# A change to a kernel

A Trainium2 kernel in raw Bass. Each change is traced through the code before it is run; then its result is given, and at the end why.

## The inputs

From the reference program:

~~~python
D_MODEL = 1024
BATCH = 1
SEQ = 256
DEPTH = 1
CHUNK = 64
MIX_WIDTH = D_MODEL
CONV_WIDTH = MIX_WIDTH // 2
CONV_KSIZE = 31
RW_WIDTH = MIX_WIDTH - CONV_WIDTH
RW_HEAD_DIM = 64
RW_HEADS = RW_WIDTH // RW_HEAD_DIM
LORA_W = 64
LORA_A = 64
LORA_G = 128
RW_PROJ = 3 * RW_WIDTH + LORA_W + LORA_A + LORA_G
IN_PROJ = 2 * CONV_WIDTH + RW_PROJ
PEER_HEADS = 8
PEER_NKEYS = 128
PEER_TOPK = 16
PEER_QDIM = 256
PEER_N_EXPERTS = PEER_NKEYS * PEER_NKEYS
PEER_TOKEN_BLOCK = 128
ALPHA = (2.0 * DEPTH) ** 0.25
BETA = (8.0 * DEPTH) ** -0.25
LN_EPS = 1e-5
GN_EPS = 64e-5
MEM_LEN = 256
HEAD_DIM = 64
EPS = 1e-6
CONV_CH = D_MODEL // 4
MOBA_WIDTH = D_MODEL // 2
N_MOBA_HEADS = MOBA_WIDTH // HEAD_DIM
GLA_WIDTH = D_MODEL // 4
N_GLA_HEADS = 4
GLA_DV = GLA_WIDTH // N_GLA_HEADS
GLA_DK = GLA_DV // 2
GLA_KEY_WIDTH = N_GLA_HEADS * GLA_DK
GLA_GATE_RANK = 16
GLA_GATE_NORMALIZER = 16.0
GLA_CHUNK = 64
MOBA_BLOCK = 256
MOBA_TOPK = 3
MOBA_QCHUNK = 32
CONV_K = 3
N_XATTN_HEADS = 4
def setup_inputs(seed=0):
    out = dict(first_inputs(seed))
    for name, value in second_inputs(seed + 1).items():
        if name != "x":
            out[name + "_2"] = value
    return out
def setup_inputs(seed=0):
    import zlib
    import numpy as np
    out = dict(_drawn_inputs(seed))
    spreads = {}
    factors = {'cond_b': 3.762,
     'conv_b': 6.8,
     'conv_ln_g': 8.0,
     'conv_ln_b': 8.0,
     'rw_w2': 8.0,
     'rw_a0': 8.0,
     'rw_kk': 8.0,
     'rw_ka': 7.241,
     'rw_rk': 3.635,
     'rw_lnx_g': 8.0,
     'rw_lnx_b': 8.0,
     'sc_conv_b_2': 6.086,
     'gla_b_gate_2': 8.0,
     'gla_norm_g_2': 3.992,
     'norm_xattn_g_2': 8.0,
     'norm_mem_g_2': 7.272,
     'ffn_conv_b_2': 23.459,
     'norm_ffn_g_2': 8.0}
    for name, (base, spread) in spreads.items():
        noise = np.random.default_rng([zlib.crc32(name.encode()), seed]).standard_normal(out[name].shape)
        drawn = base * np.exp(spread * noise) if base else spread * noise
        out[name] = __import__('jax').numpy.asarray(drawn.astype(out[name].dtype))
    for name, factor in factors.items():
        out[name] = (out[name] * factor).astype(out[name].dtype)
    return out
~~~

## The kernel

This version passes the check below. Parts that the changes do not touch are left out, as marked.

~~~python
from contextlib import ExitStack
import math
import concourse.bass as bass
from concourse import mybir
F32 = mybir.dt.float32
U32 = mybir.dt.uint32
F32R = mybir.dt.float32r
ALU = mybir.AluOpType
ACT = mybir.ActivationFunctionType
AX = mybir.AxisListType.X
P = 128
SEQ = 256
# ... lines 13 to 15 left out
CHUNK = 64
# ... lines 17 to 21 left out
NHEAD = 8
HD = 64
NKEYS = 128
PEER_H = 8
TOPK = 16
# ... lines 27 to 29 left out
LOWEST = -3.0e38
FF = 2752
FF_PAIRS = -(-FF // P)
PROJ = ("gqk", "v1", "q0", "ch", "q1", "k0", "k1", "v0", "gv", "go", "cc", "cb")
SLOTS = 4
SLOT = 4096
BANKS = 8
PARAM_LOADS = 37
LAST = SEQ // P * PEER_H - 1
V_ON_DVE = 4
WARM = 5
RW_ORDER = (6, 2, 3, 0, 1, 4, 5)
SPLIT_IN = (("in_conv", 3), ("in_conv", 0), ("in_conv", 1), ("in_rw", 6), ("in_rw", 2), ("in_rw", 3))
MOD_ORDER = (2, 0, 3, 1, 4, 5, 6, 7, 8, 9, 10, 11)
MOD_BESIDE = {2: 4, 4: 5, 8: 6, 16: 7}
LEVELS = (2, 4, 8, 16, 32)
TAPS_BESIDE = {2: 2, 4: 3, 8: 3}
PAIR_HEADS = ((0, 2), (1, 3), (4, 6), (5, 7))
PLACE = {h: 2 * p + i for p, two in enumerate(PAIR_HEADS) for i, h in enumerate(two)}
# ... lines 49 to 54 stand in the diff
    return [(("mod", b), "dve" if b < 4 else "act")]
JOBS = [(("c_T",), "act")]
for _b in (2, 0):
    JOBS += part_jobs(_b) + modulation_jobs(_b)
JOBS += part_jobs(3)
JOBS += [(("x_T", t, 0), "act") for t in range(NT)]
JOBS += modulation_jobs(3) + part_jobs(1) + modulation_jobs(1) + [(("x_T", t, 1), "act") for t in range(NT)]
JOBS += [(("in_conv", 2), "act"), (("params",), "act")] + [(("in_conv", i), "dve" if i < 2 else "act") for i in (3, 0, 1)]
JOBS += [(("in_rw", i), "dve") for i in RW_ORDER[:2]]
JOBS += [((n, i), "act") for n in ("lora_w", "lora_a") for i in range(2)]
JOBS += [(("in_rw", 3), "dve")] + [(("lora_g", i), "act") for i in range(2)]
JOBS += [(("in_rw", 0), "dve"), (("kk_sq",), "act"), (("in_rw", 1), "dve")] + [(("kk_n", j), "dve") for j in range(NPAIR)]
JOBS += [(("in_rw", i), "dve") for i in (4, 5)]
JOBS += [(("rw_T", n, t), "act") for n in ("kkd", "kend", "bend") for t in range(NT)]
JOBS += [(("pair", 0, p), "dve") for p in range(len(PAIR_HEADS))]
JOBS += [(("bonus", i), "dve") for i in range(2)] + [(("rw_T", "v", t), "act") for t in range(NT)]
JOBS += [(("pair", 1, p), "dve") for p in range(len(PAIR_HEADS))]
for _t in range(NT):
    JOBS += [(("mv", _t), "act"), (("inv_T", _t), "act"), (("inv_move", _t), "act")]
# ... lines 74 to 98 left out
JOBS += [(("query", 4), "act"), (("query", 5), "act"), (("scores", 4), "act")]
JOBS += [(("query", 6), "act"), (("scores", 5), "act"), (("query", 7), "act"), (("scores", 6), "act"), (("scores", 7), "act")]
# ... lines 101 to 129 left out
def assign_banks():
    bank_of, before = {}, {}
    job_in, kept, turn = [None] * BANKS, set(), 0
    for job, _ in JOBS:
# ... lines 134 to 145 left out
        if job in bank_of:
            kept.remove(bank_of[job])
            continue
        ahead = BEGINS_AHEAD.get(job, [])
        for j in ahead + [job]:
# ... lines 151 to 157 left out
            if j in ahead:
                kept.add(b)
# ... lines 160 to 172 left out
for _tile in RAW_TILES:
    RAW_AT.append((COLS, sum(n for _, n in _tile)))
# ... lines 175 to 177 left out
def weight_blocks():
    blocks = [(("cond", 2), 0, ("modp", 2)), (("cond", 0), 1, ("modp", 0)), (("cond", 3), 2, ("modp", 3)),
# ... lines 180 to 186 left out
              (("held", "keys"), 2, ("scores", 7)), (("wq", 0), 1, ("query", 1, 1)),
# ... lines 188 to 198 left out
def block_kernel(nc, A, out):
    ctx = ExitStack()
    with ctx:
        sems, counts = {}, {}
        def sem(name):
            if name not in sems:
                sems[name] = ctx.enter_context(nc.semaphore(name))
            return sems[name]
# ... lines 207 to 210 left out
        emptied = {"act": sem("emptied_by_act"), "dve": sem("emptied_by_dve"), "dots": sem("u_free"), "conv": sem("conv_ready")}
# ... lines 212 to 217 left out
        for t in range(NT):
            turn["h2_P", t] = ("dots", (t + 1) * PEER_H * TOPK)
# ... lines 220 to 226 left out
        def was_emptied(eng, *name):
            by, n = turn[name]
            eng.wait_ge(emptied[by], n)
# ... lines 230 to 248 left out
        iota = sb("iota", [P, TOPK])
# ... lines 250 to 255 left out
        st = sb("st", [P, 64])
# ... lines 257 to 261 left out
        arena = sb("arena", [P, ARENA])
# ... lines 263 to 309 left out
        chunk_decay = st[:, 32:48].rearrange("p (a b) -> p a b", b=NCH)
# ... lines 311 to 316 left out
        keysT = ring[:, 2, 0:2 * PEER_H * P].rearrange("p (a b) -> p a b", b=P)
        q_of = ring[:, 2, 2 * PEER_H * P:2 * PEER_H * P + 4 * SEQ].rearrange("p (a b c) -> p a b c", a=2, b=2)
        memx = ring[:, 2, 0:NT * D].rearrange("p (a b) -> p a b", b=D)
        memT = ring[:, 2, NT * D:].rearrange("p (a b) -> p a b", b=SEQ)
        s12 = at(0, NT * PEER_H + 1, 2 * NKEYS)
# ... lines 322 to 326 left out
        TK = 23808
        tk = at(TK, 2, NKEYS)
        cand = at(TK + 256, TOPK, TOPK)
        hit = at(TK + 512, 2, TOPK, TOPK)
        SM = 22784
        best = at(SM, 2, TOPK)
        best_i = at(SM + 32, 2 * TOPK).bitcast(U32).rearrange("p (a b) -> p a b", b=TOPK)
        best_f = at(SM + 64, 2, TOPK)
        sc = at(SM + 96, TOPK)
        sc_i = at(SM + 112, TOPK).bitcast(U32)
        half_i = at(SM + 128, 2 * TOPK).bitcast(U32).rearrange("p (a b) -> p a b", b=TOPK)
        half_f = at(SM + 160, 2, TOPK)
        picked = at(SM + 192, 2, TOPK)
        gate_e = at(SM + 224, TOPK)
# ... lines 341 to 344 left out
        stage = at(SM + 864, 2 * TOPK).bitcast(U32).rearrange("p (a b) -> p a b", b=TOPK)
        experts = at(SM + 304, (NT * PEER_H + 1) * TOPK).bitcast(U32)
        gates = at(SM + 592, (NT * PEER_H + 1) * TOPK)
# ... lines 348 to 377 left out
        top, total = at(28128, NHEAD, NT), at(28144, NHEAD, NT)
# ... lines 379 to 435 left out
        for name, s, _ in BLOCKS:
# ... lines 437 to 451 left out
        def loaded(eng, *name):
            s, n, _ = place[name]
# ... lines 454 to 468 left out
        def _(sp):
# ... lines 470 to 472 left out
            for name, s, free_after in BLOCKS:
# ... lines 474 to 481 left out
                if name == ("w_lr",):
                    sp.wait_ge(sem("v_in_7"), 2 * NT * PEER_H * 16)
# ... lines 484 to 490 left out
        def _(pool):
# ... lines 492 to 516 left out
            for e in range(2):
                h = slice(HD * e, HD * e + HD)
# ... lines 519 to 534 left out
            for e in range(2):
                own = slice(CHUNK * e, CHUNK * e + CHUNK)
# ... lines 537 to 545 left out
            for i, back in enumerate((0, -P, 0)):
                v = alibi[:, i * P:(i + 1) * P]
                step(g.iota(v, pattern=[[1, P]], base=back, channel_multiplier=-1, allow_small_or_imprecise_dtypes=True))
# ... lines 549 to 551 left out
            step(g.iota(iota[:, :], pattern=[[1, TOPK]], base=0, channel_multiplier=0, allow_small_or_imprecise_dtypes=True))
# ... lines 553 to 558 left out
            def add_taps(n):
                for k in range(tap["k"], tap["k"] + n):
                    pool.wait_ge(sem("tap_ready"), k)
                    signal(g.tensor_tensor(conv[:, 2:4, :], conv[:, 2:4, :], taps(k), ALU.add), sem("taps_added"))
# ... lines 563 to 565 left out
            for i, b in enumerate(LEVELS):
                for t in range(NT):
# ... lines 568 to 571 left out
                    signal(g.tensor_tensor(off_t[:, i % 2, t, :, :], pairs[:, t, :, 0, :],
                                           level[:, i + 1, :].unsqueeze(1).to_broadcast([P, NHEAD, CHUNK]), ALU.mult),
# ... lines 574 to 576 left out
            def copy_rows(n):
                pool.wait_ge(sem("experts_ready"), n + 1)
                g.tensor_copy(stage[:, n % 2, :], experts[:, n * TOPK:(n + 1) * TOPK]).then_inc(sem("staged"), 1)
            def gather(n):
                pool.wait_ge(sem("staged"), n + 1)
                for r in range(2):
                    left = (2 * n + r - 1) * 8
                    for j in range(8):
# ... lines 585 to 587 left out
                        g.indirect_dma_start(u_rows[:, j, :], None, A["peer_u"], bass.IndirectOffsetOnAxis(ap=row, axis=0)
                                             ).then_inc(sem(f"u_in_{j}"), 16)
                    for j in range(8):
# ... lines 591 to 593 left out
                        g.indirect_dma_start(v_rows[:, j, :], None, A["peer_v"], bass.IndirectOffsetOnAxis(ap=row, axis=0)
                                             ).then_inc(sem(f"v_in_{j}"), 16)
                        if (r, j) == (1, 3) and n < LAST:
                            copy_rows(n + 1)
            copy_rows(0)
            for n in range(LAST + 1):
                gather(n)
        @block.tensor
        def _(pe):
# ... lines 603 to 671 left out
            def split_in(kind, i):
# ... lines 673 to 676 left out
                for e in range(2):
                    f = slice(e * P, (e + 1) * P)
# ... lines 679 to 741 left out
            low_rank("lora_w", slice(0, 64), 0, 12)
            low_rank("lora_a", slice(64, P), 0, 12)
            in_rw(3)
            low_rank("lora_g", slice(0, P), 512, 13)
# ... lines 746 to 753 left out
            for j in range(NPAIR):
                b, rows = begin("kk_n", j), slice(32 * j, 32 * j + 32)
# ... lines 756 to 761 left out
            half_of = lambda n: slice(CHUNK * n, CHUNK * n + CHUNK)
# ... lines 763 to 854 left out
            def state_in(*chunks):
                banks = {c: begin("psi", c) for c in chunks}
                for h in range(NHEAD):
                    out_ = half_of(h % 2), slice(HD * (h // 2), HD * (h // 2) + HD)
                    ch = slice(h * HD, (h + 1) * HD)
# ... lines 860 to 921 left out
            for t in range(NT):
# ... lines 923 to 926 left out
                for c in range(max(2 * t, 1), 2 * t + 2):
                    src = psi[:, 0, :, :] if c == 1 else state[:, c - 2, :, :]
                    half = CHUNK * (c % 2)
# ... lines 930 to 976 left out
            def scores(h, *t):
# ... lines 978 to 1151 left out
            for j in range(NPAIR):
                b = begin("att_o", j)
                for e in range(2):
                    i, ch = 2 * j + e, slice(HD * e, HD * e + HD)
                    was_emptied(pe, "att_T", i)
                    vh = slice(HD * i, HD * i + HD)
# ... lines 1158 to 1162 left out
            def mixed_out(t, i, between=None):
                lo = low("w_out_2", i).rearrange("p (k n) -> p k n", n=512)
                pe.wait_ge(sem(f"out2_split_{i}"), 1)
                b, tok = (early if between else begin)("out2", t, i), slice(t * P, (t + 1) * P)
                for k in (2, 3, 4, 5, 6, 7, 0, 1):
# ... lines 1168 to 1171 left out
                    elif k == 0:
                        pe.wait_ge(sem("y2_split"), 2)
                        if between:
                            between()
# ... lines 1176 to 1187 left out
            def mem_scores(t):
                was_emptied(pe, "xq", t)
                two = [begin("xs", t, e) for e in range(2)]
                for j in range(2):
                    for e in range(2):
                        ch = slice(HD * e, HD * e + HD)
# ... lines 1194 to 1248 left out
            def down(kt, t, i):
                n = min(P, FF - kt * P)
                w = low("down", kt // 4)[0:n, (kt % 4) * D:(kt % 4 + 1) * D]
                tok, half = slice(t * P, (t + 1) * P), slice(i * 512, i * 512 + 512)
                return products(acc[t, i], (hi_ff[0:n, kt, tok], lo_ff[0:n, kt, tok]), (hi_down[0:n, down_part(kt), half], w[:, half]),
# ... lines 1254 to 1268 left out
        def _(act):
# ... lines 1270 to 1283 left out
            def std(t, e, scale=1.0):
                n_std["n"] += 1
                act.wait_ge(sem("var_ready"), n_std["n"])
                signal(fn(st[:, 4 + t:5 + t], st[:, 2 * t + 1:2 * t + 2], ACT.Sqrt, bias=eps[:, e:e + 1], scale=scale),
# ... lines 1288 to 1292 left out
            for e, tile in enumerate(RAW_TILES):
                at_ = 0
                for name, n in tile:
# ... lines 1296 to 1306 left out
                    else:
                        flat = A[name]
                        while len(flat.shape) > 1:
                            flat = flat.rearrange("a b -> (a b)") if len(flat.shape) == 2 else flat.rearrange("a b c -> (a b) c")
                        loads.setdefault(e, []).append((raw[at_:at_ + n, e, :], flat.rearrange("(a b) -> a b", b=P)))
# ... lines 1312 to 1328 left out
            for i in range(2):
                for t in range(NT):
                    k, tok = slice(4 * i, 4 * i + 4), slice(t * P, (t + 1) * P)
# ... lines 1332 to 1485 left out
            def query(h, *t):
                tok, n = (slice(t[0] * P, t[0] * P + P), P) if t else (slice(0, SEQ), SEQ)
                if h >= 2:
                    computed(act, "scores", h - 2, *(t if h < 6 and t else (NT - 1,) if h < 6 else ()))
# ... lines 1490 to 1492 left out
            def scores(h, *t):
                if t:
                    computed(act, "scores", h, *t)
                    empty(fn(s12[:, h + PEER_H * t[0], :], bank("scores", h, *t)[:, 0:2 * NKEYS], ACT.Copy), "scores", h, *t)
                else:
                    take(s12[:, h:h + PEER_H + 1:PEER_H, :], "scores", h)
            def soft(heads):
                act.wait_ge(sem("best_ready"), heads)
                fn(gate_e, sc, ACT.Exp, bias=st[:, 50:51], accum_out=st[:, 51:52]).then_inc(sem("soft_ready"), 1)
            def gate_diagonals(n, r):
                act.wait_ge(sem("gates_ready"), n + 1)
                act.nop(nofuse=True)
                act.drain()
                for j in range(8):
                    fn(gate_diag[:, j, :], ident[:, :], ACT.Copy, scale=gates[:, bass.ds(n * TOPK + (8 * r + j), 1)])
            def activate(n, between=None):
                for r in range(2):
                    act.wait_ge(sem("u_free"), n * 16 + 8 * (r + 1))
                    fn(gz[:, r, :], z[:, r, :], ACT.Gelu).then_inc(sem("gelu_ready"), 1)
                    act.drain()
                    if not isinstance(n, int) or n * 2 + r > 1:
                        act.wait_ge(sem("v_free"), n * 16 + 8 * (r - 1))
                    first = V_ON_DVE if isinstance(n, int) and (n, r) == (LAST, 1) else 0
# ... lines 1516 to 1519 left out
                    if not (isinstance(n, int) and n == LAST):
# ... lines 1521 to 1525 left out
                    if between:
                        between(r)
            def queries_beside_0(r):
                query(4 + r)
                if r:
                    scores(4)
            def queries_beside_1(r):
                if r == 0:
                    query(6)
                    scores(5)
                    query(7)
                    scores(6)
                    scores(7)
            input_T(0)
            std(1, 0)
            for what, h in FIRST_SCORES:
                query(h, 0) if what == "query" else scores(h, 0)
                if (what, h) == ("query", 1):
                    soft(1)
                elif (what, h) == ("scores", 1):
                    std(1, 0)
            input_T(1)
            for what, h in FIRST_SCORES:
                query(h, 1) if what == "query" else scores(h, 1)
# ... lines 1550 to 1570 left out
            for t in range(NT):
                if t:
                    for tm in range(NT):
                        std(tm, 2, 1.0 / D)
                    activate(t * PEER_H, memory)
                with act.Fori(2 if t == 0 else t * PEER_H + 1, PEER_H if t == 0 else LAST) as n:
                    activate(n)
            activate(LAST)
# ... lines 1579 to 1590 left out
            def high_h(name, t):
                for i in range(2):
                    k, tok = slice(4 * i, 4 * i + 4), slice(t * P, (t + 1) * P)
# ... lines 1594 to 1629 left out
            for h in range(NHEAD):
                for t in range(NT):
                    p = sc2[:, h, 0:P] if t == 0 else sc2[:, h, P:3 * P]
                    ins = fn(p, p, ACT.Exp, bias=top[:, h, t:t + 1], accum_out=total[:, h, t:t + 1])
# ... lines 1634 to 1643 left out
            def mixed_high(n):
                act.wait_ge(sem("mix2_ready"), n)
                k = (slice(6, 8), slice(0, 2))[n - 1]
# ... lines 1647 to 1675 left out
            def mem_exp(t):
                act.wait_ge(sem("xs_max_ready"), t + 1)
                for e in range(2):
                    for j in range(2):
                        h = 2 * j + e
                        ins = fn(xs[:, h, t, :], bank("xs", t, e)[:, j * SEQ:(j + 1) * SEQ], ACT.Exp, bias=top[:, h, t:t + 1],
# ... lines 1682 to 1752 left out
        def _(dve):
# ... lines 1754 to 1761 left out
            def rstd(t):
                n_std["n"] += 1
                dve.wait_ge(sem("std_ready"), n_std["n"])
                step(v.reciprocal(st[:, 6 + t:7 + t], st[:, 4 + t:5 + t]))
# ... lines 1766 to 1771 left out
            def statistics(src, t, i):
                bn = st[:, 8 + 12 * t:20 + 12 * t].rearrange("p (a b) -> p a b", b=6)
                step(v.bn_stats(bn[:, i, :], src[:, i * 512:(i + 1) * 512]))
            def mean_and_variance(t):
                signal(v.bn_aggr(st[:, 2 * t:2 * t + 2], st[:, 8 + 12 * t:20 + 12 * t]), sem("var_ready"))
            def centred(dst, src, t):
                return v.tensor_scalar(dst, src, st[:, 2 * t:2 * t + 1], st[:, 6 + t:7 + t], ALU.subtract, ALU.mult)
            def mean_square(junk, src, t):
                signal(v.scalar_tensor_tensor(out=junk, in0=src, scalar=1.0, in1=src, op0=ALU.mult, op1=ALU.mult,
                                              accum_out=st[:, 2 * t + 1:2 * t + 2]), sem("var_ready"))
            def mod_bias(i):
# ... lines 1783 to 1786 left out
                empty(v.scalar_tensor_tensor(out=mod_sum, in0=cond_b, scalar=ident[:, i:i + 1], in1=bank("modp", i), op0=ALU.mult,
                                             op1=ALU.add), "modp", i)
# ... lines 1789 to 1798 left out
            for i in range(2):
                half = slice(i * 512, i * 512 + 512)
                computed(dve, "mod", 2 + i)
                for t in range(NT):
                    ins = v.scalar_tensor_tensor(out=xn[:, t, half], in0=bank("mod", 2 + i), scalar=1.0, in1=xn[:, t, half],
                                                 op0=ALU.add, op1=ALU.mult)
# ... lines 1805 to 1808 left out
                for t in range(NT):
                    ins = v.tensor_tensor(xn[:, t, half], xn[:, t, half], bank("mod", i), ALU.add)
# ... lines 1811 to 1813 left out
            for n, (i, t) in enumerate((i, t) for i in range(2) for t in range(NT)):
                k, tok = slice(4 * i, 4 * i + 4), slice(t * P, (t + 1) * P)
                dve.wait_ge(sem("h1_high"), n + 1)
                signal(v.tensor_tensor(lo_h1[:, k, tok], hT[:, k, tok], hi_h1[:, k, tok], ALU.subtract), sem("h1_split"))
            def in_low(p):
                (w, _), (dst, _) = in_columns(slot, *SPLIT_IN[p]), in_columns(low, *SPLIT_IN[p])
# ... lines 1820 to 1824 left out
            step(v.tensor_scalar(keep_ka[:, :], col[:, COL["rw_ka"]:COL["rw_ka"] + 4], -1.0, 1.0, ALU.mult, ALU.add))
            signal(v.tensor_scalar(keep_mu[:, :], col[:, COL["mu_shift"]:COL["mu_shift"] + 14], -1.0, 1.0, ALU.mult, ALU.add),
# ... lines 1827 to 1833 left out
            def shift(i):
                dve.wait_ge(sem("shift_kept"), RW_ORDER.index(i) + 1)
                for e in range(2):
                    f = 2 * i + e
                    ins = v.scalar_tensor_tensor(out=rw[:, f, 1:SEQ], in0=bank("in_rw", i)[:, e * SEQ:e * SEQ + SEQ - 1],
                                                 scalar=col_of("mu_shift", f), in1=rw[:, f, 1:SEQ], op0=ALU.mult, op1=ALU.add)
# ... lines 1840 to 1843 left out
            def convolve(n):
                for k in range(tap["n"], min(tap["n"] + n, CONV_K)):
                    settled()
                    for j in (0, 1):
                        u, w = u_pad[:, j, k:k + SEQ], col_of("conv_w", 4 * k + j)
                        if k == 0:
                            ins = v.tensor_scalar(conv_acc[:, j, :], u, w, col_of("conv_b", j), ALU.mult, ALU.add)
                        else:
                            dst = conv if k == CONV_K - 1 else conv_acc
                            ins = v.scalar_tensor_tensor(out=dst[:, j, :], in0=u, scalar=w, in1=conv_acc[:, j, :], op0=ALU.mult, op1=ALU.add)
# ... lines 1854 to 1857 left out
            decay_b = st[:, 32:48].unsqueeze(2).to_broadcast([P, NPAIR * NCH, CHUNK])
# ... lines 1859 to 1865 left out
            for j in range(NPAIR):
                step(v.tensor_tensor_scan(cum[:, j, :], restart[:, :], sig_w[:, j, :], 0.0, ALU.mult, ALU.add))
# ... lines 1868 to 1870 left out
            for j in range(NPAIR):
                step(v.tensor_scalar(kend[:, j, :], rate_a[:, j, :], col_of("rw_ka", j), keep_ka[:, j:j + 1], ALU.mult, ALU.add))
# ... lines 1873 to 1909 left out
            heads = lambda m: m.unsqueeze(1).to_broadcast([P, NHEAD, CHUNK])
            mask = earlier_c.rearrange("p a b -> p (a b)").unsqueeze(1).to_broadcast([P, 4, P])
            for t in range(NT):
# ... lines 1913 to 1925 left out
                signal(v.tensor_tensor(invT[:, t, :, :], invT[:, t, :, :], heads(ident_c), ALU.add), sem("inv_start"))
            was_emptied(dve, "rw_T", "bend", 1)
            for c in (1, 2):
                step(v.tensor_tensor(phi[:, c - 1, :, :], ident_c.unsqueeze(1).to_broadcast([P, NPAIR, HD]),
                                     chunk_decay[:, :, c:c + 1].to_broadcast([P, NPAIR, HD]), ALU.mult))
            convolve(3)
            mod_bias(MOD_BESIDE[2])
            for blk in LEVELS:
                for t in range(NT):
                    for name, m in (("inv_n", inv), ("inv_t", invT)):
                        if name == "inv_n" and blk == 32:
                            continue
# ... lines 1938 to 1940 left out
                        empty(v.tensor_tensor(part, part, more, ALU.add), name, t, blk)
# ... lines 1942 to 1945 left out
            def add_change(c):
                computed(dve, "phi", c)
                empty(v.tensor_tensor(phi[:, c - 1, :, :], phi[:, c - 1, :, :],
                                      bank("phi", c)[:, 0:NPAIR * HD].rearrange("p (a b) -> p a b", b=HD), ALU.add), "phi", c)
            def add_read(t):
                for e in range(2):
                    computed(dve, "rdw", t, e)
                    empty(v.tensor_tensor(rdw[:, t, :, e * CHUNK:(e + 1) * CHUNK],
                                          bank("rdw", t, e)[:, 0:NPAIR * CHUNK].rearrange("p (a b) -> p a b", b=CHUNK),
                                          kr[:, :, t, 1, e * CHUNK:(e + 1) * CHUNK], ALU.add), "rdw", t, e)
            def add_state(c):
                computed(dve, "state", c)
                was_emptied(dve, "psi", c)
                empty(v.tensor_tensor(state[:, c - 1, :, :], bank("state", c)[:, 0:NPAIR * HD].rearrange("p (a b) -> p a b", b=HD),
                                      psi[:, c, :, :], ALU.add), "state", c)
# ... lines 1961 to 1967 left out
            empty(v.tensor_tensor(conv, conv, bank("conv_mean")[:, 0:SEQ].unsqueeze(1).to_broadcast([P, 4, SEQ]), ALU.subtract),
                  "conv_mean")
            for t in range(NT):
                computed(dve, "y_state", t)
                was_emptied(dve, "y_local", t, 1)
                s = slice(0 if t else CHUNK, P)
                y = y_rw[:, :, t * P:(t + 1) * P][:, :, s]
                empty(v.tensor_tensor(y, y, bank("y_state", t).rearrange("p (a b) -> p a b", b=P)[:, :, s], ALU.add), "y_state", t)
# ... lines 1976 to 1984 left out
            signal(v.tensor_tensor(conv, conv, conv_r.unsqueeze(1).to_broadcast([P, 4, SEQ]), ALU.mult), sem("conv_n_ready"))
# ... lines 1986 to 1992 left out
            for j in range(NPAIR):
                step(v.tensor_scalar(y_rw[:, j, :], y_rw[:, j, :], col_of("rw_lnx_g", j), col_of("rw_lnx_b", j), ALU.mult, ALU.add))
            settled()
            step(v.tensor_tensor(y_rw, y_rw, k_, ALU.add))
# ... lines 1997 to 2000 left out
            def norm(dst, src, t, gain, shift_, stats=True):
# ... lines 2002 to 2006 left out
                step(v.scalar_tensor_tensor(out=dst, in0=src, scalar=st[:, 2 * t:2 * t + 1], in1=gain, op0=ALU.subtract, op1=ALU.mult))
                rstd(t)
                return v.scalar_tensor_tensor(out=dst, in0=dst, scalar=st[:, 6 + t:7 + t], in1=shift_, op0=ALU.mult, op1=ALU.add)
            def add_gated(name, gate, t, alpha=ALPHA):
                for i in range(2):
                    half = slice(i * 512, i * 512 + 512)
                    computed(dve, name, t, i)
                    empty(v.tensor_tensor(h2[:, t, half], bank(name, t, i), gate[:, half], ALU.mult), name, t, i)
                    settled()
                    step(v.scalar_tensor_tensor(out=x[:, t, half], in0=x[:, t, half], scalar=alpha, in1=h2[:, t, half], op0=ALU.mult,
                                                op1=ALU.add))
                    settled()
                    statistics(x[:, t, :], t, i)
                settled()
            dve.wait_ge(sem("rows_in"), 32)
            was_emptied(dve, "mod", 11)
            for t in range(NT):
                add_gated("out1", gate1, t)
                step(norm(x[:, t, :], x[:, t, :], t, ln1_g, ln1_b, stats=False))
# ... lines 2026 to 2127 stand in the diff
                if between:
                    between()
                rstd(t)
                signal(v.tensor_scalar(r_diag[t][:, :], ident[:, :], st[:, 6 + t:7 + t], None, ALU.mult), sem("mix_T_ready"))
            def lr_low():
                dve.wait_ge(sem("proj_high"), 1)
                w, dst = (m("w_lr")[:, 0:KD * 16].rearrange("p (k n) -> p k n", n=16) for m in (slot, low))
                signal(v.tensor_tensor(dst, w, hi_lr[:, :, :], ALU.subtract), sem("proj_split"))
            normed_input(0)
            dve.wait_ge(sem("gelu_ready"), 2 * LAST + 2)
            step(v.tensor_tensor(aw, gz[:, 1, :], gates[:, LAST * TOPK + 8:LAST * TOPK + 16], ALU.mult))
            settled()
            for j in range(V_ON_DVE):
                dve.wait_ge(sem(f"v_in_{j}"), LAST * 32 + 32)
                if j == 0:
                    step(v.tensor_scalar(y_dve, v_rows[:, j, :], aw[:, j:j + 1], None, ALU.mult))
                else:
                    step(v.scalar_tensor_tensor(out=y_dve, in0=v_rows[:, j, :], scalar=aw[:, j:j + 1], in1=y_dve, op0=ALU.mult,
                                                op1=ALU.add))
# ... lines 2147 to 2149 left out
            step(v.scalar_tensor_tensor(out=x[:, 1, :], in0=x[:, 1, :], scalar=ALPHA, in1=y_dve, op0=ALU.mult, op1=ALU.add))
            settled()
            after_peer(1, 1.0)
# ... lines 2153 to 2156 left out
            def scaled(name, t):
                rms(t)
                signal(v.tensor_scalar(r_diag[t][:, :], ident[:, :], st[:, 6 + t:7 + t], None, ALU.mult), sem(name + "_ready"))
            def gained(name, gain, t):
                for i in range(2):
                    computed(dve, name, t, i)
                    g = col[:, COL[gain] + 4 * i:COL[gain] + 4 * i + 4].unsqueeze(2).to_broadcast([P, 4, P])
                    empty(v.tensor_tensor(hT[:, 4 * i:4 * i + 4, t * P:(t + 1) * P],
                                          bank(name, t, i).rearrange("p (a b) -> p a b", b=P), g, ALU.mult), name, t, i)
            def residual(name, t, *halves):
                for i in halves or range(2):
                    half = slice(i * 512, i * 512 + 512)
                    computed(dve, name, t, i)
                    empty(v.tensor_tensor(x[:, t, half], x[:, t, half], bank(name, t, i), ALU.add), name, t, i)
                settled()
            n_h = {"n": 0}
            def low_h(t):
                for i in range(2):
                    k, tok = slice(4 * i, 4 * i + 4), slice(t * P, (t + 1) * P)
# ... lines 2176 to 2178 left out
            def proj_low(p):
                (w, _), (dst, _) = proj_columns(slot, PROJ[p]), proj_columns(low, PROJ[p])
# ... lines 2181 to 2193 left out
            empty(v.tensor_scalar(g_b, bank("gate")[:, 0:SEQ], col_of("gla_b_gate_2", 0), None, ALU.add), "gate")
# ... lines 2195 to 2200 left out
            signal(v.tensor_tensor_scan(g_l, restart[:, :], g_b, 0.0, ALU.mult, ALU.add), sem("gate_cum_ready"))
# ... lines 2202 to 2208 left out
            g_end = chunks(g_e)[:, :, CHUNK - 1:CHUNK].to_broadcast([P, NCH, CHUNK])
            signal(v.tensor_tensor(chunks(kend2), chunks(kdd), g_end, ALU.mult), sem("gla_in_ready"))
            proj_low(5)
            for h in range(4):
                computed(dve, "gla", h)
                empty(v.tensor_tensor(g_at[:, h, :, :], bank("gla", h)[:, 0:SEQ].rearrange("p (a b) -> p a b", a=NT),
                                      earlier[:, 1, :].unsqueeze(1).to_broadcast([P, NT, P]), ALU.mult), "gla", h)
            for p in (6, 7, 8):
                proj_low(p)
            for h in range(NHEAD):
                computed(dve, "att", h)
                empty(v.scalar_tensor_tensor(out=sc2[:, h, :], in0=alibi[:, :], scalar=2.0 ** (-8.0 * (h + 1) / NHEAD),
                                             in1=bank("att", h)[:, 0:3 * P], op0=ALU.mult, op1=ALU.add), "att", h)
            settled()
            step(v.tensor_reduce(top[:, :, 0], sc2[:, :, 0:P], AX, ALU.max, negate=True))
            signal(v.tensor_reduce(top[:, :, 1], sc2[:, :, P:3 * P], AX, ALU.max, negate=True), sem("att_max_ready"))
# ... lines 2225 to 2229 left out
            step(v.tensor_tensor(sc2[:, :, 0:P], sc2[:, :, 0:P], total[:, :, 0:1].to_broadcast([P, NHEAD, P]), ALU.mult))
            signal(v.tensor_tensor(sc2[:, :, P:3 * P], sc2[:, :, P:3 * P], total[:, :, 1:2].to_broadcast([P, NHEAD, 2 * P]), ALU.mult),
                   sem("att_p_ready"))
            for c in range(NCH - 1):
# ... lines 2234 to 2236 left out
                if c == 0:
                    signal(v.memset(st[:, 60:61], 0.0), sem("gla_state_ready"))
                else:
                    e = (c + 1) * CHUNK - 1
                    signal(v.scalar_tensor_tensor(out=g_s[:, c, :], in0=g_s[:, c - 1, :], scalar=g_e[:, e:e + 1], in1=g_u,
                                                  op0=ALU.mult, op1=ALU.add), sem("gla_state_ready"))
# ... lines 2243 to 2249 left out
            for k in range(3):
                for j in range(2):
                    w = col_of("sc_conv_w_2", 2 * k + j)
                    if k == 0:
                        step(v.tensor_scalar(ch2[:, j, :], cpad[:, j, 0:SEQ], w, col_of("sc_conv_b_2", j), ALU.mult, ALU.add))
                    else:
                        step(v.scalar_tensor_tensor(out=ch2[:, j, :], in0=cpad[:, j, k:k + SEQ], scalar=w, in1=ch2[:, j, :],
                                                    op0=ALU.mult, op1=ALU.add))
# ... lines 2258 to 2262 left out
            def mixed_low(n):
                dve.wait_ge(sem("y2_high"), n)
                k = (slice(6, 8), slice(0, 2))[n - 1]
# ... lines 2266 to 2282 left out
            def mem_max(t):
                for e in range(2):
                    computed(dve, "xs", t, e)
                    ins = v.tensor_reduce(top[:, e:4:2, t], bank("xs", t, e).rearrange("p (a b) -> p a b", a=2), AX, ALU.max, negate=True)
                    step(ins) if e == 0 else signal(ins, sem("xs_max_ready"))
            def mem_weights(t):
# ... lines 2289 to 2291 left out
                signal(v.tensor_tensor(xs[:, :, t, :], xs[:, :, t, :], total[:, 0:4, t:t + 1].to_broadcast([P, 4, SEQ]), ALU.mult),
# ... lines 2293 to 2330 left out
            for i in range(FF_PAIRS):
                n = min(P, FF - i * P)
                dve.wait_ge(sem("ff_tap_ready"), 2 * i + 2)
                for back in (1, 2):
                    for g, name in enumerate(("ffn_a", "ffn_g")):
                        c = COL[name] + (3 - back) * FF_PAIRS + i
                        u = ff_u[0:n, i % 4, g, back:SEQ]
                        ins = v.scalar_tensor_tensor(out=u, in0=bank("up", i)[0:n, g * SEQ:(g + 1) * SEQ - back], scalar=col[0:n, c:c + 1],
                                                     in1=u, op0=ALU.mult, op1=ALU.add)
# ... lines 2340 to 2361 left out
            for t in range(NT):
                residual("down", t)
                rms(t, fin)
                signal(v.scalar_tensor_tensor(out=fin[:, t, :], in0=x[:, t, :], scalar=st[:, 6 + t:7 + t], in1=fin_g, op0=ALU.mult,
# ... lines 2366 to 2386 left out
~~~

## The check

Each version is built for the chip and then run in the instruction-level simulator with its race detector on. The run must end, and the outputs must be finite and agree with the reference within bounds. A version can fail by a data race, a semaphore race, a deadlock, NaN or inf, wrong values, a read of memory that it has not written, or a refusal by the build. The simulator fills memory that was never written with NaN and refuses most reads of bytes that still belong to an earlier tile. The race detector takes semaphore waits and drains, with what follows from them, as order. Queue order serves between TensorE's matmuls and transposes, except in the row-tile case below; on another engine it does not order a compute instruction's write after an earlier compute instruction's read, whatever the distance. It also counts as data races, when nothing orders them, two engines on one PSUM bank and 32-partition quadrant, reads included; two matmuls from different row tiles of one tiling mode into one bank and quadrant; and two Pool instructions in which different Q7 cores both read or both write the same 16 partitions, the cores being counted from each operand's start partition. A wait on an engine's compute instruction covers its earlier compute instructions. Most reads of SBUF or PSUM bytes last written under another tensor's name are refused, padding included.

## Change 1, to the kernel above

~~~diff
--- before.py
+++ after.py
@@ -49,6 +49,7 @@
 CROSSED = 4
 IN_TWO_BANKS = ("inv_w", "inv_n")
 FIRST_SCORES = (("query", 0), ("scores", 0), ("query", 1), ("query", 2), ("scores", 1), ("query", 3), ("scores", 2), ("scores", 3))
+PICK_STEPS = 17
 def part_jobs(b):
     return [(("modp", b), "dve")]
 def modulation_jobs(b):
@@ -2026,102 +2027,132 @@
                 settled()
                 if t == 0:
                     signal(norm(h2[:, t, :], x[:, t, :], t, scale2, shift2), sem("h2_ready"))
-            def pick(m):
-                v.tensor_copy(tk.rearrange("p a b -> p (a b)"), s12[:, bass.ds(m, 1), :].rearrange("p a b -> p (a b)"))
-                v.drain()
+            flat = cand.rearrange("p a b -> p (a b)")
+            def pick_scores(m):
+                def chosen(k):
+                    dve.wait_ge(sem("picked"), m * PICK_STEPS + k)
+                v.tensor_copy(tk.rearrange("p a b -> p (a b)"), s12[:, bass.ds(m, 1), :].rearrange("p a b -> p (a b)")
+                              ).then_inc(sem("picked"), 1)
+                yield
                 for top in range(2):
                     e = slice(8 * top, 8 * top + 8)
-                    for half in range(2):
-                        v.max(best[:, half, e], tk[:, half, :])
-                    v.drain()
-                    for half in range(2):
-                        v.max_index(best_i[:, half, e], best[:, half, e], tk[:, half, :])
+                    chosen(3 * top + 1)
+                    v.max(best[:, 0, e], tk[:, 0, :])
+                    v.max(best[:, 1, e], tk[:, 1, :]).then_inc(sem("picked"), 1)
+                    yield
+                    chosen(3 * top + 2)
+                    v.max_index(best_i[:, 0, e], best[:, 0, e], tk[:, 0, :])
+                    v.max_index(best_i[:, 1, e], best[:, 1, e], tk[:, 1, :]).then_inc(sem("picked"), 1)
+                    yield
                     if top == 0:
-                        v.drain()
-                        for half in range(2):
-                            v.match_replace(tk[:, half, :], best[:, half, e], tk[:, half, :], LOWEST)
-                        v.drain()
-                v.drain()
+                        chosen(3)
+                        v.match_replace(tk[:, 0, :], best[:, 0, e], tk[:, 0, :], LOWEST)
+                        v.match_replace(tk[:, 1, :], best[:, 1, e], tk[:, 1, :], LOWEST).then_inc(sem("picked"), 1)
+                        yield
+                chosen(6)
                 v.tensor_tensor(cand, best[:, 0, :].unsqueeze(2).to_broadcast([P, TOPK, TOPK]),
                                 best[:, 1, :].unsqueeze(1).to_broadcast([P, TOPK, TOPK]), ALU.add)
-                v.tensor_copy(best_f, best_i)
-                v.drain()
-                flat = cand.rearrange("p a b -> p (a b)")
-                for top in range(2):
-                    e = slice(8 * top, 8 * top + 8)
-                    v.max(sc[:, e], flat)
-                    v.drain()
-                    v.max_index(sc_i[:, e], sc[:, e], flat)
-                    if top == 0:
-                        v.tensor_scalar(st[:, 50:51], sc[:, 0:1], -1.0, None, ALU.mult)
-                        v.drain()
-                        v.match_replace(flat, sc[:, e], flat, LOWEST)
-                        v.drain()
-                v.drain()
+                v.tensor_copy(best_f, best_i).then_inc(sem("picked"), 1)
+                yield
+                chosen(7)
+                v.max(sc[:, 0:8], flat).then_inc(sem("picked"), 1)
+                yield
+                chosen(8)
+                v.tensor_scalar(st[:, 50:51], sc[:, 0:1], -1.0, None, ALU.mult)
+                v.max_index(sc_i[:, 0:8], sc[:, 0:8], flat).then_inc(sem("picked"), 1)
+                yield
+            def pick_experts(m):
+                def chosen(k):
+                    dve.wait_ge(sem("picked"), m * PICK_STEPS + k)
+                chosen(9)
+                v.match_replace(flat, sc[:, 0:8], flat, LOWEST).then_inc(sem("picked"), 1)
+                yield
+                chosen(10)
+                v.max(sc[:, 8:16], flat).then_inc(sem("picked"), 1)
+                yield
+                chosen(11)
+                v.max_index(sc_i[:, 8:16], sc[:, 8:16], flat).then_inc(sem("picked"), 1)
+                yield
+                chosen(12)
                 v.tensor_scalar(half_i[:, 0, :], sc_i, 4, None, ALU.logical_shift_right).then_inc(sem("best_ready"), 1)
-                v.tensor_scalar(half_i[:, 1, :], sc_i, TOPK - 1, None, ALU.bitwise_and)
-                v.drain()
-                v.tensor_copy(half_f, half_i)
-                v.drain()
+                v.tensor_scalar(half_i[:, 1, :], sc_i, TOPK - 1, None, ALU.bitwise_and).then_inc(sem("picked"), 1)
+                yield
+                chosen(13)
+                v.tensor_copy(half_f, half_i).then_inc(sem("picked"), 1)
+                yield
+                chosen(14)
                 v.tensor_tensor(hit, half_f.unsqueeze(3).to_broadcast([P, 2, TOPK, TOPK]),
-                                iota[:, :].unsqueeze(1).unsqueeze(1).to_broadcast([P, 2, TOPK, TOPK]), ALU.is_equal)
-                v.drain()
-                v.tensor_tensor(hit, hit, best_f.unsqueeze(2).to_broadcast([P, 2, TOPK, TOPK]), ALU.mult)
-                v.drain()
-                v.tensor_reduce(picked, hit, AX, ALU.add)
-                v.drain()
+                                iota[:, :].unsqueeze(1).unsqueeze(1).to_broadcast([P, 2, TOPK, TOPK]), ALU.is_equal
+                                ).then_inc(sem("picked"), 1)
+                yield
+                chosen(15)
+                v.tensor_tensor(hit, hit, best_f.unsqueeze(2).to_broadcast([P, 2, TOPK, TOPK]), ALU.mult).then_inc(sem("picked"), 1)
+                yield
+                chosen(16)
+                v.tensor_reduce(picked, hit, AX, ALU.add).then_inc(sem("picked"), 1)
+                yield
+                chosen(17)
                 v.scalar_tensor_tensor(out=experts[:, bass.ds(m * TOPK, TOPK)], in0=picked[:, 0, :], scalar=float(NKEYS),
                                        in1=picked[:, 1, :], op0=ALU.mult, op1=ALU.add).then_inc(sem("experts_ready"), 1)
+                yield
+            def finish(steps):
+                for _ in steps:
+                    pass
             def weigh_head(m):
                 dve.wait_ge(sem("soft_ready"), m + 1)
                 v.reciprocal(st[:, 51:52], st[:, 51:52])
                 v.drain()
                 v.tensor_scalar(gates[:, bass.ds(m * TOPK, TOPK)], gate_e, st[:, 51:52], None, ALU.mult
                                 ).then_inc(sem("gates_ready"), 1)
-            def dots(n, t, between=None, after=None):
-                if isinstance(n, int) and n % PEER_H == 0:
+            def dots(n, t, beside=(None, None), after=None):
+                if n % PEER_H == 0:
                     dve.wait_ge(sem("h2_placed"), t + 1)
                 for r in range(2):
-                    if not (isinstance(n, int) and n == 0):
+                    if n:
                         dve.wait_ge(sem("gelu_ready"), n * 2 + (r - 1))
                     for j in range(8):
+                        if (r, j) == (1, 7) and n < LAST:
+                            weigh_head(n + 1)
+                        if beside[r]:
+                            next(beside[r])
                         dve.wait_ge(sem(f"u_in_{j}"), n * 32 + 16 * (r + 1))
                         ins = v.scalar_tensor_tensor(out=u_rows[:, j, :], in0=u_rows[:, j, :], scalar=1.0, in1=h2_banks[t],
                                                      op0=ALU.mult, op1=ALU.mult, accum_out=z[:, r, j:j + 1])
                         ins.then_inc(sem("u_free"), 1)
-                    if isinstance(n, int) and n == LAST:
-                        continue
-                    if r == 0:
-                        if between:
-                            between()
-                        pick(n + 1)
-                        if after:
-                            after()
-                    else:
-                        weigh_head(n + 1)
+                    if beside[r]:
+                        finish(beside[r])
+                    if (n, r) == (0, 0):
+                        finish(pick_experts(1))
+                        was_emptied(dve, "scores", 2, 0)
+                    if r == 0 and after:
+                        after()
             was_emptied(dve, "scores", 0, 0)
-            pick(0)
+            finish(pick_scores(0))
+            finish(pick_experts(0))
             weigh_head(0)
             signal(norm(h2[:, 1, :], x[:, 1, :], 1, scale2, shift2), sem("h2_ready"))
-            dots(0, 0, lambda: was_emptied(dve, "scores", 1, 0))
-            dots(1, 0, lambda: was_emptied(dve, "scores", 2, 0))
+            was_emptied(dve, "scores", 1, 0)
+            dots(0, 0, (pick_scores(1), pick_scores(2)))
+            was_emptied(dve, "scores", 3, 0)
+            dots(1, 0, (pick_experts(2), pick_scores(3)))
             was_emptied(dve, "scores", 7)
             def after_peer(t, alpha=ALPHA):
                 dve.wait_ge(sem("rows2_in"), 32)
                 add_gated("y2", gate2, t, alpha)
                 step(norm(x[:, t, :], x[:, t, :], t, ln2_g, ln2_b, stats=False))
                 settled()
-            with dve.Fori(2, PEER_H) as n:
-                dots(n, 0)
+            for n in range(2, PEER_H):
+                dots(n, 0, (pick_experts(n + 1), pick_scores(n + 2)))
             loaded(dve, "mem")
             for t in range(NT):
                 mean_square(ring[:, 2, (NT + t) * D:(NT + t + 1) * D], memx[:, t, :], t)
             for t in range(NT):
                 rstd(t)
                 signal(v.tensor_scalar(memx[:, t, :], memx[:, t, :], st[:, 6 + t:7 + t], None, ALU.mult), sem("memn_ready"))
-            dots(PEER_H, 1, after=lambda: after_peer(0))
-            with dve.Fori(PEER_H + 1, LAST) as n:
-                dots(n, 1)
+            dots(PEER_H, 1, (pick_experts(PEER_H + 1), pick_scores(PEER_H + 2)), lambda: after_peer(0))
+            for n in range(PEER_H + 1, LAST - 1):
+                dots(n, 1, (pick_experts(n + 1), pick_scores(n + 2)))
+            dots(LAST - 1, 1, (pick_experts(LAST), None))
             dots(LAST, 1)
             def normed_input(t, between=None):
                 mean_square(xn1[:, t, :], x[:, t, :], t)
~~~

### Trace

1. Hunks in order.
   - `PICK_STEPS = 17` is added.
   - `pick` is split into generators `pick_scores` and `pick_experts`. They touch tk, best, best_i, best_f, cand, sc, sc_i, half_i, half_f, hit, picked, `st[:, 50:51]` and experts. Drains become increments and waits on a new semaphore "picked".
   - `finish` is new.
   - `dots` takes a pair `beside`, steps it once per j, and moves `weigh_head(n + 1)` to before the dot at (1, 7).
   - The opening calls and their `was_emptied` waits move.
   - Both `dve.Fori` loops become Python loops. `dots(LAST - 1, ...)` is peeled.

2. Does the count agree with 17? `pick_scores` increments at copy (1), max/index/replace (2, 3, 4), max/index (5, 6), cand with best_f (7), `sc[:, 0:8]` (8) and `sc_i[:, 0:8]` (9). Its waits are `chosen(3 * top + 1)` = 1 then 4, `chosen(3 * top + 2)` = 2 then 5, then 3, 6, 7, 8. `pick_experts` increments 10 to 17 and waits 9 to 17. The experts write increments only experts_ready. The sum is 17.

3. Are picks issued in sequence, as `m * PICK_STEPS + k` needs?
   - Start: s0, e0. dots(0): s1, then `finish(pick_experts(1))`, then s2. dots(1): e2, s3.
   - Middle, n=5: e6, s7. n=7: e8, s9. n=8: e9, s10.
   - End: the loop stops at n=13 with e14, s15. dots(14): e15 and None. dots(15): none.
   
   The order is s0 e0 s1 e1 up to s15 e15. At each wait exactly m*17+k increments have been issued, for example e15 waits at 255+17 = 272. Every one must have landed, so no later increment can satisfy a wait. All are on DVE, with no clear.

4. Generator length: each has 9 yields and is called 8 times in a half. `next` therefore never meets exhaustion, and `finish` runs the ninth step. Local `top` and `e` shadow nothing needed, and `flat` is defined before use.

5. RAW with the drains gone. The Trainium skill's VectorE page warns that the pipeline DRAIN does not make a same-engine read-after-write safe and that a semaphore does.
   - max reads tk after 1, index reads best after 2, and the in-place replace comes after 3.
   - The second max comes after 4 and its index after 5.
   - cand and `best_f` come after 6, and max over flat after 7.
   - `st[:, 50:51]` and sc_i come after 8.
   - Replace comes after 9, max after 10, index after 11, half_i after 12, half_f after 13, hit after 14, its product after 15, the reduce after 16 and experts after 17.
   
   Where one step has two instructions, the second carries the increment, and a wait on it covers the earlier one. At half_i the first goes to best_ready and the second to picked 13, which covers both.

6. WAR inside DVE. Copy of s(m+1) has no wait of its own; does it overwrite tk while it is read? tk's last reader is increment 6, and `chosen(6)` of the previous pick passed. cand's last reader is 12. best_f's last reader is 16, waited before the next s. picked is read by the experts instruction with no picked increment. Its next writer is step 17 of the next pick, behind waits on later DVE increments that cover that read. Ordered.

7. sc and `st[:, 50:51]` are read on ScalarE by `soft`, `fn(gate_e, sc, ACT.Exp, bias=st[:, 50:51], ...)`. Could s(n+2), running in r=1 of dots(n), overwrite them before head n+1's soft is done? Its steps at j=0..6 are 1 to 7 and touch neither. At j=7 the code first runs `weigh_head(n + 1)`, whose wait is `soft_ready` >= n+2, and only then issues step 8 (sc). Step 9 (st 50) follows in `finish`. For s1, `weigh_head(0)` already waited for 1. For s2 in dots(0), weigh_head(1) waits for 2. The order is exact.

8. gate_e and `st[:, 51:52]`: the next soft writes them after best_ready n+3, raised by e(n+2) in dots(n+1). That DVE increment comes after weigh_head(n+1) and covers it. Inside weigh_head the drain between reciprocal and multiply remains.

9. Does the moved weigh_head create a cycle? It now waits with u_free at 16n+15 issued, before the eighth dot of r=1. ScalarE's `activate` waits for `n * 16 + 8 * (r + 1)`, which is 16n+16 in r=1. If soft of head n+1 lay behind that, both would stop. The placement is in left-out lines 1521 to 1525, so it is not settled by print. What is printed: e(n+1) raises best_ready at step j=3 of r=0, so soft can run after the r=0 GELU at 16n+8, which all eight r=0 dots provide. No printed line places it behind 16n+16. This remains a residual risk.

10. Removed and moved waits on s12. s1 has `was_emptied(dve, "scores", 1, 0)` before dots(0). s2 has the wait for (2, 0) after r=0. s3 has the wait for (3, 0) before dots(1). s4 and later come after `was_emptied(dve, "scores", 7)`. Token block 1 entries for h < 4 are emptied in the second FIRST_SCORES loop, before that. Each name exists, since FIRST_SCORES holds scores 0 to 3.

11. Can those earlier waits stall for ever? ScalarE does scores(1, 0), then `std(1, 0)`, which needs the norm of `h2[:, 1, :]`. DVE issues that norm before waiting for (1, 0). scores(2, 0) and (3, 0) follow in printed ScalarE order before input_T(1), with no u_free wait printed between. TensorE's bank turns are partly left out; h2_P alone depends on dots, at 128. No cycle in the printed lines.

12. Dots themselves. `if n:` equals the former condition for integers. z is rewritten only after gelu_ready n*2+r-1. u_rows is read after `u_in_{j}` at 32n+16(r+1), unchanged. experts_ready for head n+1 still follows r=0 of dots(n), so the experts_ready wait in `copy_rows(n + 1)` does not depend on anything later. For n=15, e15 finished in dots(14).

13. State now alive between dots(7) and dots(8): sc, cand, best_f, sc_i and st 50. The memory statistics there write st columns 1, 3 and 4 to 7 and ring slot 2, while the pick buffers sit in the arena from 22784 and 23808. `after_peer(0)` comes after e9 and before s10, as pick 9 stood before. No overlap with live state.

14. The unrolled loops use `bass.ds` with an integer, as `pick(0)` did. ScalarE keeps its own Fori with equal absolute counts. Operands are those of the old instructions, so no new engine or PSUM rule applies. The tail reads `gates` of LAST after gelu_ready 32, which follows u_free 256 and hence weigh_head(15).

15. Weighing: no race, bad count or unwritten read follows from the printed lines. The riskiest new access is the write of `sc[:, 0:8]` by s(n+2) against ScalarE's soft, closed by `weigh_head(n + 1)` placed before `next(beside[r])` at (1, 7). The doubt left is the hidden soft placement, which would give a deadlock. The forecast is that the version passes.

Verdict before the run: it passes the check (chance of passing: 84 in 100).

### Result

The version passed the check. It also gave the right result on a Trainium2 chip.

## Why change 1 passed

A near version failed with a data race:

~~~text
RaceCondition: Single-core race (core 0)
WRITE(arena) without proper synchronization with prior op READ(arena) which is Activation instruction #260, but this WRITE is only synchronized with Activation instructions through #223.
Prior Instruction I-7976 : ACT Activation wait:S[best_ready]>=2 out=[dt.float32@arena_set+23008:[[28160, 128], [1, 16]], dt.float32@st_set+51:[[64, 128], [1, 1]]] in=[dt.float32@arena_set+22880:[[28160, 128], [1, 16]], dt.float32@st_set+50:[[64, 128], [1, 1]], 1, 0] func=ActivationFunctionType.Exp  update:S[soft_ready]++1
[cut]
~~~

From that version to this one (the hunks that bear on the fault; 2 others are left out):

~~~diff
--- before.py
+++ after.py
@@ -2106,10 +2106,12 @@
                                 ).then_inc(sem("gates_ready"), 1)
             def dots(n, t, beside=(None, None), after=None):
-                if isinstance(n, int) and n % PEER_H == 0:
+                if n % PEER_H == 0:
                     dve.wait_ge(sem("h2_placed"), t + 1)
                 for r in range(2):
-                    if not (isinstance(n, int) and n == 0):
+                    if n:
                         dve.wait_ge(sem("gelu_ready"), n * 2 + (r - 1))
                     for j in range(8):
+                        if (r, j) == (1, 7) and n < LAST:
+                            weigh_head(n + 1)
                         if beside[r]:
                             next(beside[r])
@@ -2120,14 +2122,9 @@
                     if beside[r]:
                         finish(beside[r])
-                    if isinstance(n, int) and n == LAST:
-                        continue
-                    if r == 0:
-                        if isinstance(n, int) and n == 0:
-                            finish(pick_experts(1))
-                            was_emptied(dve, "scores", 2, 0)
-                        if after:
-                            after()
-                    else:
-                        weigh_head(n + 1)
+                    if (n, r) == (0, 0):
+                        finish(pick_experts(1))
+                        was_emptied(dve, "scores", 2, 0)
+                    if r == 0 and after:
+                        after()
             was_emptied(dve, "scores", 0, 0)
             finish(pick_scores(0))
~~~

The easiest place to break is `sc`. In the second half of `dots(n)`, `pick_scores(n + 2)` overwrites `sc[:, 0:8]` and `st[:, 50:51]`, which ScalarE's `soft` for head n+1 still reads. `weigh_head(n + 1)` keeps it right: its `soft_ready` wait for n+2 stands at `(r, j) == (1, 7)`, before `next(beside[r])` issues the eighth step, `v.max(sc[:, 0:8], flat)`. The `st[:, 50:51]` write comes one step later, in `finish`.

The near version had `weigh_head(n + 1)` after all eight dots and `finish`. Its message names the read: the Exp waiting for `best_ready` >= 2, so head 1, with input at 22880, which is SM + 96 = `sc`, and output at 23008, which is `gate_e`. The WRITE instruction is cut; it is likely the `v.max` of `pick_scores(2)` in `dots(0)`. Until then the only `soft_ready` value DVE had waited for was 1, in `weigh_head(0)`; its other waits on ScalarE, such as `was_emptied(dve, "scores", 2, 0)`, evidently did not cover that Exp, since the message says "only synchronized with Activation instructions through #223".

The deciding rule is in the check's text and the message: a write on one engine after a read on another needs semaphore order.

The drains inside the pick are replaced by `chosen(k)` waits. The Trainium skill's VectorE page says a semaphore makes a same-engine read-after-write safe.

The trace in hindsight. The forecast was right. Step 7 decided it: it names the read in the near version's message and the write that most likely raced with it.

Step 9 is false for n=0: "e(n+1) raises best_ready at step j=3 of r=0". Head 1's `pick_experts(1)` runs in `finish` after all eight r=0 dots; j=3 holds from n=1 to 14. Step 11's "h2_P alone depends on dots, at 128" gives only t=0; `(t + 1) * PEER_H * TOPK` is 256 for t=1.

That "alone", the bank turns of step 11 and the placement of `soft` in step 9 rested on left-out lines. The completed run settles the deadlock doubt for both.

The other counts hold: 17 increments, nine yields in each generator, 272 at the last wait, `u_free` 256 before `gelu_ready` 32.

To carry over. When steps of a later item are interleaved ahead of the current one, find the first step that overwrites a buffer another engine still reads, and check that the wait on that reader is issued before that step and not merely in the same loop body.
